# A change to a kernel

A Trainium2 kernel in raw Bass. Each change is traced through the code before it is run; then its result is given, and at the end why.

## The inputs

From the reference program:

~~~python
D_MODEL = 1024
BATCH = 1
SEQ = 512
DEPTH = 1
DEC_BATCH = 8
DEC_SEQ = 8
PAST_LEN = 2048
PAGE_SIZE = 128
ATT_WIDTH = D_MODEL // 2
SSM_WIDTH = D_MODEL - ATT_WIDTH
HEAD_DIM = 64
N_HEADS = ATT_WIDTH // HEAD_DIM
BRANCHES = ((128, 1), (512, 4), (2048, 16))
MAX_WINDOW = 2048
BLK = 128
SSM_GROUP = 16
N_SSM_GROUPS = SSM_WIDTH // SSM_GROUP
SSM_STATE = 64
DT_MIN = 0.001
DT_MAX = 0.1
PEER_HEADS = 8
N_KEYS = 128
N_EXPERTS = N_KEYS * N_KEYS
PEER_TOPK = 16
D_KEY = 256
PEER_BLOCK = 128
PLE_DIM = 256
ALPHA = (2 * DEPTH) ** 0.25
BETA = (8 * DEPTH) ** -0.25
LN_EPS = 1e-5
kernel_name = "hybrid_s5_dilated_peer_decoder_step"
~~~

The reference program's inputs, by name, type and shape:

~~~text
x_prompt: float32 [1, 512, 1024]
x_sample: float32 [8, 8, 1024]
cache_k: float32 [1, 8, 2048, 8, 64]
cache_v: float32 [1, 8, 2048, 8, 64]
state_ssm_re: float32 [1, 8, 32, 64]
state_ssm_im: float32 [1, 8, 32, 64]
p_prompt: float32 [1, 1, 512, 256]
p_sample: float32 [1, 8, 8, 256]
w_in: float32 [1, 1024, 2048]
b_in: float32 [1, 2048]
lam_re: float32 [1, 32, 64]
lam_im: float32 [1, 32, 64]
log_dt: float32 [1, 32]
ssm_b_re: float32 [1, 32, 64, 16]
ssm_b_im: float32 [1, 32, 64, 16]
ssm_c_re: float32 [1, 32, 16, 64]
ssm_c_im: float32 [1, 32, 16, 64]
ssm_d: float32 [1, 32, 16]
w_glu: float32 [1, 512, 512]
b_glu: float32 [1, 512]
g_att_out: float32 [1, 512]
g_ssm_out: float32 [1, 512]
w_out: float32 [1, 1024, 1024]
b_out: float32 [1, 1024]
ln1_g: float32 [1, 1024]
ln1_b: float32 [1, 1024]
w_pq: float32 [1, 1024, 2048]
sub_keys1: float32 [1, 128, 128]
sub_keys2: float32 [1, 128, 128]
peer_u: float32 [1, 16384, 1024]
peer_v: float32 [1, 16384, 1024]
w_ple: float32 [1, 256, 1024]
w_ple_gate: float32 [1, 1024, 1024]
ln2_g: float32 [1, 1024]
ln2_b: float32 [1, 1024]
~~~

## The kernel

This version passes the check below. Parts that the changes do not touch are left out, as marked.

~~~python
from contextlib import ExitStack
import numpy as np
import concourse.bass as bass
from concourse import mybir
F32 = mybir.dt.float32
U32 = mybir.dt.uint32
ALU = mybir.AluOpType
ACT = mybir.ActivationFunctionType
AX = mybir.AxisListType
P = 128
D = 1024
DC = D // P
AW = 512
CT = AW // P
NH, HD = 8, 64
SEQ, NB, NT = 512, 8, 8
# ... lines 17 to 19 left out
BLOCKS = QB + 1
# ... lines 21 to 25 left out
NK = COLD + 512
# ... lines 27 to 29 left out
PH, PK = 8, 16
EXP = PH * PK
NKEY = 128
ALPHA = 2.0 ** 0.25
EPS = 1e-5
RING = 8
HALF = RING // 2
PAIR = 2
TG = 32
SG = P // TG
STEPS = QB * EXP + EXP // 2
# ... lines 41 to 47 left out
def column(i, at, n):
    return slice(i * RING + at, i * RING + at + n) if isinstance(i, int) else bass.ds(i * RING + at, n)
def block_of(half_turn):
    return half_turn * HALF // EXP
def token_groups(h):
    b, at = divmod(h, 2 * EXP // RING)
    if b == QB:
        return [at] * HALF if at < 2 else [0, 1, 0, 1]
    if at in (0, 1, 30, 31):
# ... lines 57 to 61 left out
def spread_count(b):
    return 8 * b if b < BLOCKS else 8 * QB + 4
# ... lines 64 to 70 left out
                half_turn(i, x)
        h0 = h1 // 2 * 2
    for h in range(h0, h1):
        half_turn(h // 2, h % 2)
# ... lines 75 to 89 stand in the diff
        k = n - ATT_STEP
        now = [2 * k, 2 * k + 1] if 0 <= k < NH // 2 else []
        was = [2 * k - 2, 2 * k - 1] if 1 <= k <= NH // 2 else []
# ... lines 93 to 130 stand in the diff
NORM_AT = 18
LOOK_AT = 24
DECODE_AT = 64
DECODE_TURNS = 3
# ... lines 135 to 137 left out
GATE_AT = PICK_AT + 13
GATE_TURNS = 4
FINISHED = [2, 0, 1, 3, 4]
def order_of_work():
# ... lines 142 to 148 stand in the diff
        qb = two[0] // NH
        at[k] += [("scores", i) for i in two]
        at[k + 1] += [("bias", i) for i in two] + [("exps", i) for i in two] + [("turn_probs", i) for i in two]
        at[k + 2] += [("invert", i) for i in two] + [("copy_pt", i) for i in two] + [("values", i) for i in two]
        at[k + 3] += [("norm_out", i) for i in two]
        if two[1] % NH == NH - 1:
            at[k + 3] += [("squares", qb), ("turn_att", qb)]
            at[k + 4].append(("att_out", qb))
            at[k + 5].append(("keep_squares", qb))
    def pick(n, t):
        at[t + 1].append(("tops", *picks[n], 0))
        at[t + 2].append(("tops", *picks[n], 1))
        at[t + 3].append(("cross", *picks[n]))
        at[t + 4].append(("resolve", *picks[n]))
    def look(t, n):
        at[t] += [("ask", *picks[n])]
        at[t + 1] += [("ask_out", *picks[n])]
        at[t + 2] += [("match", *picks[n])]
        at[t + 3] += [("match_out", *picks[n])]
    for n in range(1, 4):
        pick(n, 6 * (n - 1))
        at[6 * (n - 1) + 5].append(("lay", *picks[n]))
    t = NORM_AT - 1
    at[t] += [("rms", 1), ("rms_root", 1)]
    for b in range(1, QB):
        u = t + 2 * (b - 1)
        if b == 1:
            at[u + 1].append(("rms_inverse", 1))
        at[u].append(("project", b, 0))
        at[u + 1] += [("residual_half", b, 0), ("project", b, 1)]
        at[u + 2] += [("residual_half", b, 1), ("root", b)]
        at[u + 3].append(("normal", b))
    at[LOOK_AT - 3].append(("turn", 1))
# ... lines 182 to 233 left out
    order = []
    turn = 0
    for n in range(total + 1):
        if at[n] or n % BLOCK_TURNS in (0, 2, 30, 31) or n == total:
            if n > turn:
                order.append(("experts", turn, n))
            turn = n
            order += at[n]
    return order + [("finish", QB)]
ORDER = order_of_work()
def build(nc, A):
    ctx = ExitStack()
    with ctx:
        def sb(name, shape, dt=F32):
            return ctx.enter_context(nc.sbuf_tensor(name, shape, dt))
        def sem(name):
            return ctx.enter_context(nc.semaphore(name))
        W = sb("W", [P, 4, 4096])
        R = sb("R", [P, 16384])
        E = sb("E", [P, 19456])
        Wf = W[:, :, :].rearrange("p a b -> p (a b)")
        def view(base, at, *dims):
            n = int(np.prod(dims))
            v = base[:, at:at + n]
            if len(dims) == 2:
                v = v.rearrange("p (a b) -> p a b", a=dims[0])
            if len(dims) == 3:
                v = v.rearrange("p (a b c) -> p a b c", a=dims[0], b=dims[1])
            return v
        ident = sb("ident", [P, P])
        iota = sb("iota", [P, PK])
        ones = sb("ones", [P, 2])
        cols = sb("cols", [P, 28])
        qcols = sb("qcols", [P, CT])
        ssq = sb("ssq", [P, 2, BLOCKS])
        mv = sb("mv", [P, BLOCKS, 2])
        rstd = sb("rstd", [P, BLOCKS])
        stats = sb("stats", [P, 12])
        lnrow = sb("lnrow", [P, 4])
# ... lines 273 to 278 stand in the diff
        uT = view(E, 7168, CT, SEQ)
        mixT = view(E, 5120, DC, SEQ)
        kT = view(E, 9216, CT, SEQ)
        vS = view(E, 11264, QB, AW)
        qS = view(E, 13312, CT, ST)
        kS = view(E, 13568, CT, ST)
# ... lines 285 to 292 stand in the diff
        junk_rest = view(E, 3584, AW // 2)
        hB = [view(E, D * b, D) for b in range(QB)] + [view(E, 13312, D)]
        hT = view(E, 4096, DC, P)
        mixS = view(E, 4096, DC, ST)
        keysT = view(E, 18688, 2, NKEY)
        tv = view(E, 18944, 4, PK)
        ti = view(E, 19008, 4, PK).bitcast(U32)
        sc = view(E, 19072, 2, PK)
        ci = view(E, 19104, 2, PK).bitcast(U32)
        cab = view(E, 19136, 2, 2 * PK).bitcast(U32)
        cabf = view(E, 19200, 2, 2 * PK)
        e12 = view(E, 19264, 2, 2 * PK)
        gx = view(E, 19328, 2, PK)
        gsm = view(E, 19360, 2)
# ... lines 307 to 326 stand in the diff
        tc = view(R, 0, SJ, P)
        ts = view(R, 2048, SJ, P)
        tm = view(R, 4096, 2, 4, P)
# ... lines 330 to 343 left out
        ring = [view(R, 2 * D * r, 2 * D) for r in range(RING)]
        xs = [view(Wf, 8192 + 1024 * i, SJ, ST) for i in range(2)]
        poolt1 = view(Wf, 10240, SJ, ST)
        poolt2 = view(Wf, 11264, SJ, ST)
        glu = view(Wf, 8192, CT, AW)
        wout_first = [view(Wf, 0, DC, 512), view(Wf, 4096, DC, 512)]
        wout = [view(E, 9216, DC, 512), view(E, 14592, DC, 512)]
        parts_of = [[view(Wf, 4096, DC, 512)] + [view(R, 4096 * i, DC, 512) for i in range(3)]]
        parts_of += [[view(Wf, 4096, DC, 512), view(E, 9216, DC, 512), view(E, 14592, DC, 512),
                      view(E, 5120, DC, 512)]] * (QB - 1)
        parts_of.append([view(Wf, 4096, DC, 512), view(E, 5120, DC, 512), view(E, 9216, DC, 512),
# ... lines 355 to 357 left out
        qblk = view(Wf, 4096, NB, CT, ST)
        sbias = view(Wf, 6144, NK + NB * ST)
# ... lines 360 to 375 left out
        bank = ctx.enter_context(nc.psum_tensor("bank", [P, 8, 512], F32))
# ... lines 377 to 386 left out
        in_gate, in_rows2, in_keys, in_fold = sem("in_gate"), sem("in_rows2"), sem("in_keys"), sem("in_fold")
        in_pq = [sem(f"in_pq{i}") for i in range(4)]
        ysem, outs, kv_left = sem("ysem"), sem("outs"), sem("kv_left")
        os_zero, so_copied, so_turned = sem("os_zero"), sem("so_copied"), sem("so_turned")
        put_done, bu_step, row_set = sem("put_done"), sem("bu_step"), sem("row_set")
# ... lines 392 to 395 left out
        proj_full = sem("proj_full")
# ... lines 397 to 400 left out
        sc_full, sc_biased, p_ready, p_turned, pt_ready, o_full, o_normed, inverted = (
            sem(n) for n in ("sc_full", "sc_biased", "p_ready", "p_turned", "pt_ready", "o_full", "o_normed",
                             "inverted"))
        at_full, at_done = sem("at_full"), sem("at_done")
        bu_full, bu_used, hs_ready, y_full, y_used = (
            sem(n) for n in ("bu_full", "bu_used", "hs_ready", "y_full", "y_used"))
        ones_set, qblk_zero, qblk_set = sem("ones_set"), sem("qblk_zero"), sem("qblk_set")
# ... lines 408 to 411 left out
        z_ready, glu_full, sig_ready, mixed, sq_full, ssq_ready = (
            sem(n) for n in ("z_ready", "glu_full", "sig_ready", "mixed", "sq_full", "ssq_ready"))
        out_full, out_used, var_ready, ln_root, h_ready = (
            sem(n) for n in ("out_full", "out_used", "var_ready", "ln_root", "h_ready"))
# ... lines 416 to 419 left out
        pq_full, pq_ready, s_full, s_ready, s_used = (
            sem(n) for n in ("pq_full", "pq_ready", "s_full", "s_ready", "s_used"))
# ... lines 422 to 425 left out
        landed = [sem(f"landed{r}") for r in range(RING)]
        y_var, y_root, y_made = sem("y_var"), sem("y_root"), sem("y_made")
        acc_used = sem("acc_used")
# ... lines 429 to 435 stand in the diff
            if kind == "v":
                wait_put(engine, PIECES.index(("v", b, 0)))
            else:
                wait_put(engine, PIECES.index((kind, c, 0 if b < 2 else 1)))
        def pbuf(i):
            return pbuf_first[:, i % 2, :] if i < NH else pbuf_rest[:, i % 2, :]
        def ptS(i):
            return pt_first[:, i % 2, :] if i < NH else pt_rest[:, i % 2, :]
        def atok(qb):
            return atok_first if qb == 0 else atok_rest
        def score_bank(i):
            return i % 2 if i < NH else 6 + i % 2
        def turn_bank(i):
            return 2 if i < NH else i % 2
        def o_of(i):
            return bank[:, 4 if i < NH else 2, HD * (i % 2):HD * (i % 2) + HD]
# ... lines 452 to 455 left out
        def _(sp):
            def load(dst, src, s):
                sp.dma_start(dst, src).then_inc(s, 16)
            def columns(w, c0, c1):
                return w.rearrange("p (c n) -> p c n", c=DC)[:, :, c0:c1]
            def eight(w):
                return w.rearrange("p (c n) -> p c n", c=DC)
# ... lines 463 to 476 left out
            load(W[:, PART_SLOT[0], :], A["w_in"][0], in_w[0])
            load(vrow, A["vrow"], in_vrow)
            load(W[:, PART_SLOT[1], :], A["w_in"][1], in_w[1])
# ... lines 480 to 495 stand in the diff
            sp.wait_ge(proj_full, len(PIECES))
            rows(0)
            load(rows1, A["rows1"], in_rows1)
            for b in range(BLOCKS):
# ... lines 500 to 513 stand in the diff
            load(wout[0], eight(A["w_out"][0]), in_out[0])
            load(wout[1], eight(A["w_out"][1]), in_out[1])
            sp.wait_ge(at_full, QB)
            sp.wait_ge(at_squared, QB)
# ... lines 518 to 522 left out
            load(parts_of[1][1], eight(A["w_pq"][1]), in_pq[1])
            sp.wait_ge(half_full, 2 * (QB - 1))
            load(parts_of[1][2], eight(A["w_pq"][2]), in_pq[2])
            load(parts_of[1][3], eight(A["w_pq"][3]), in_pq[3])
# ... lines 527 to 535 left out
            sp.wait_ge(pq_full, 4 * QB)
# ... lines 537 to 544 left out
            load(s_wout[0], eight(A["w_out"][0]), in_out[0])
# ... lines 546 to 555 left out
            sp.wait_ge(out_full, 2)
            load(parts_of[QB][1], eight(A["w_pq"][1]), in_pq[1])
            load(parts_of[QB][2], eight(A["w_pq"][2]), in_pq[2])
            sp.wait_ge(h_ready, BLOCKS)
            load(parts_of[QB][3], eight(A["w_pq"][3]), in_pq[3])
            sp.wait_ge(pq_full, 4 * QB + 2)
            load(w_gate[0], eight(A["w_gate"][0]), in_gate)
            load(rows2, A["rows2"], in_rows2)
            sp.wait_ge(pq_full, 4 * QB + 3)
            load(w_gate[1], eight(A["w_gate"][1]), in_gate)
            sp.wait_ge(pq_full, 4 * QB + 4)
            load(ple, A["w_ple"], in_gate)
            load(pT, A["pT"], in_gate)
            for n, b in enumerate(FINISHED):
                t0, m = tokens_of(b)
                sp.wait_ge(y_made, n + 1)
                sp.dma_start(A["y"][t0:t0 + m, :], ybuf[0:m]).then_inc(ysem, 16)
            sp.wait_ge(ysem, 16 * BLOCKS)
            sp.wait_ge(outs, 16 * 3)
        @block.gpsimd
        def _(pool):
# ... lines 577 to 633 left out
            with pool.Fori(0, STEPS // RING) as i:
                for half in range(2):
                    pool.wait_ge(staged, 2 * i + half + 1)
                    for s in range(HALF):
                        r = half * HALF + s
                        pool.wait_ge(slot_free, i * RING + (r + 1))
                        pool.sem_inc(granted, 1)
                        pool.indirect_dma_start(
                            ring[r], None, A["uv"],
                            bass.IndirectOffsetOnAxis(ap=stage[:, half, s:s + 1], axis=0),
                        ).then_inc(landed[r], 16)
        @block.tensor
        def _(pe):
            mm = nc.tensor.matmul
            def piece(n):
                kind, c, x = PIECES[n]
                part = "qkvu".index(kind)
                if n == 0:
                    pe.wait_ge(in_w_first, 16)
                    pe.wait_ge(in_x[0], 16)
                elif n == 1:
# ... lines 655 to 666 stand in the diff
                if kind == "v":
                    t0, m = tokens_of(c)
                    o = bank[0:m, piece_bank(n), :]
                    for k in range(DC):
                        mm(o, xT[:, k, t0:t0 + m], w[:, k, :], start=(k == 0), stop=False)
# ... lines 672 to 674 left out
                    last = mm(o, one_row[0:1, 0:m], vrow[0:1, :], start=False, stop=True)
                else:
                    for k in range(DC):
                        last = mm(bank[:, piece_bank(n), 0:WIDE], w[:, k, c * P:c * P + P],
                                  xT[:, k, x * WIDE:x * WIDE + WIDE], start=(k == 0), stop=(k == DC - 1))
                last.then_inc(proj_full, 1)
            def scores(i):
# ... lines 682 to 688 stand in the diff
                    pe.wait_ge(sc_biased, i - 1)
                mm(bank[:, score_bank(i), 0:P * (qb + 1)], qT[p0:p0 + 64, c, qb * P:qb * P + P],
                   kT[p0:p0 + 64, c, 0:P * (qb + 1)], start=True, stop=True).then_inc(sc_full, 1)
            def turn_probs(i):
                qb, _ = UNITS[i]
                pe.wait_ge(p_ready, i + 1)
                if i < NH:
# ... lines 696 to 699 left out
                if i == NH:
                    pe.wait_ge(pq_ready, 4)
                    pe.wait_ge(s_ready, 4)
# ... lines 703 to 706 left out
            def values(i):
# ... lines 708 to 711 left out
                for k in range(qb + 1):
                    last = mm(o_of(i), ptS(i)[:, k * P:k * P + P], vS[:, k, h * HD:h * HD + HD],
                              start=(k == 0), stop=(k == qb))
                last.then_inc(o_full, 1)
            def turn_att(qb):
                pe.wait_ge(o_normed, NH * (qb + 1))
                pe.wait_ge(pt_ready, NH * (qb + 1))
                if qb == 1:
                    pe.wait_ge(sums_taken, 1)
                if qb >= 2:
                    pe.wait_ge(at_done, qb)
# ... lines 723 to 726 left out
            def ssm_in(n, step):
                b, q = divmod(n, 4)
# ... lines 729 to 738 left out
                for x in range(2):
                    j = (step + x) % 4
                    r = slice(32 * j, 32 * j + 32)
                    last = mm(bank[:, 6 + x, j * P:j * P + P], Bt[r, q, x, :], uT[r, q, b * P:b * P + P],
# ... lines 743 to 747 left out
            def ssm_out(n):
                q = n % 4
                pe.wait_ge(hs_ready, n + 1)
# ... lines 751 to 757 stand in the diff
                        t = 4 * q + j
                        c = Csc[:, t, x // 2, :]
                        last = mm(bank[32 * j:32 * j + 32, 5, 0:P], c, turned[n % 2][x][:, j, :],
                                  start=(x == 0), stop=(x == 3), skip_group_check=True)
                last.then_inc(y_full, 1)
            def s_ssm_in():
                wait_put(pe, 2 * CT - 1)
                for x in range(2):
                    for t in range(SJ):
                        q, j = divmod(t, 4)
                        r = slice(32 * j, 32 * j + 32)
                        last = mm(bank[:, j, 256 * x + ST * q:256 * x + ST * q + ST], Bt[r, q, x, :], zS[r, q, :],
                                  start=True, stop=True)
                last.then_inc(sbu_full, 1)
# ... lines 772 to 778 stand in the diff
                            p0 = 32 * (j % 4)
                            last = mm(bank[p0:p0 + 32, 5, 256 + q * ST:256 + (q + 1) * ST], Craw[:, j, x, :],
# ... lines 781 to 787 stand in the diff
                    for k in range(CT):
                        last = mm(bank[:, 3, c * P:c * P + P], glu[:, k, c * P:c * P + P], uT[:, k, 0:P],
                                  start=(k == 0), stop=(k == CT - 1))
                last.then_inc(glu_full, 1)
            def glu_rest():
                pe.wait_ge(z_ready, 2)
                pe.wait_ge(ssq_ready, 1)
                pe.wait_ge(o_normed, NH)
                pe.wait_ge(bu_used, 4 * QB)
                for c in range(CT):
                    for k in range(CT):
                        last = mm(bank[:, 4 + c, 0:SEQ - P], glu[:, k, c * P:c * P + P], uT[:, k, P:SEQ],
                                  start=(k == 0), stop=(k == CT - 1))
                    last.then_inc(glu_full, 1)
            def sums_first():
                pe.wait_ge(mixed, 1)
                pe.wait_ge(ones_set, 1)
                pe.wait_ge(o_normed, NH)
                for c in range(CT):
                    last = mm(bank[:, 4, 2 * HD:2 * HD + 1], sq_first[:, c, :], ones[:, 0:1], start=(c == 0),
                              stop=(c == CT - 1))
                last.then_inc(sq_full, 1)
            def sums_rest():
                pe.wait_ge(mixed, 2)
                for b in range(1, QB):
                    for c in range(CT):
                        last = mm(bank[:, 3, b:b + 1], sq_rest[:, c, (b - 1) * P:b * P], ones[:, 0:1],
# ... lines 815 to 833 stand in the diff
                    pe.wait_ge(at_done, QB)
                    pe.wait_ge(mixed, 2)
                else:
# ... lines 837 to 839 left out
                for part in range(2):
                    for k in range(CT):
                        last = mm(bank[:, 6 + part, :], mixT[:, CT * part + k, b * P:b * P + P],
                                  wout[half][:, CT * part + k, :], start=(k == 0), stop=(k == CT - 1))
                last.then_inc(half_full, 1)
            def s_keys(b, n0, n1):
                for c in range(CT):
                    last = mm(bankf[0:ST, n0:n1], qblk[:, b, c, :], kcS[:, c, n0:n1],
                              start=(c == 0), stop=(c == CT - 1))
                return last
            def s_scores(b):
                pe.wait_ge(in_kc, 16 * (b + 1))
                if b == 0:
                    pe.wait_ge(qblk_set, 1)
                    pe.wait_ge(s_ready, 4 * QB)
# ... lines 855 to 858 left out
            def s_scores_rest(b):
                s_keys(b, FIRST_BANKS, NK)
                for c in range(CT):
                    last = mm(bankf[0:ST, NK:SK], qblk[:, b, c, :], kS[:, c, :],
# ... lines 863 to 914 left out
            def s_project(half):
# ... lines 916 to 924 left out
                if half == 1:
                    last.then_inc(out_full, 1)
            def turn_h(b, n):
# ... lines 928 to 933 left out
                if 1 <= n <= BLOCKS:
                    pe.wait_ge(pq_ready, 4 * n)
                    pe.wait_ge(s_ready, 4 * n)
# ... lines 937 to 947 left out
            def gate(b, half):
                t0, m = tokens_of(b)
                pe.wait_ge(ht_ready, BLOCKS + FINISHED.index(b) + 1)
# ... lines 951 to 958 left out
            def turn(b):
                turn_h(b, b)
            def ask(b, c):
# ... lines 962 to 965 left out
                if b == 0:
                    pe.wait_ge(in_pq[c], 16)
                elif b == 1 and c > 0:
                    pe.wait_ge(in_pq[c], 16 * 2)
                elif b == QB:
                    pe.wait_ge(in_pq[c], 16 * (2 if c == 0 else 3))
# ... lines 972 to 978 left out
                last.then_inc(pq_full, 1)
            def match(b, c):
# ... lines 981 to 985 left out
                if n >= 2:
                    pe.wait_ge(s_ready, n - 1)
# ... lines 988 to 992 left out
            def spread_h(b, x):
                pe.wait_ge(h_ready, b + 1)
                if b == 0:
                    pe.wait_ge(in_fold, 16)
                    pe.wait_ge(sig_ready, 1 + CT)
# ... lines 998 to 1008 left out
            def experts(h0, h1):
# ... lines 1010 to 1017 left out
                def half_turn(i, x):
                    js = token_groups(2 * i + x if isinstance(i, int) else h0)
                    for s in range(HALF):
                        r = HALF * x + s
                        p0 = TG * js[s]
                        pe.wait_ge(diagonal, i * RING + (r + 1))
# ... lines 1024 to 1032 left out
            parts = {"piece": piece, "ssm_in": ssm_in, "s_in": s_ssm_in, "scores": scores, "values": values,
# ... lines 1034 to 1044 left out
        def _(act):
# ... lines 1046 to 1057 left out
            def put(n):
                kind, c, x = PIECES[n]
# ... lines 1060 to 1062 left out
                act.wait_ge(proj_full, n + 1)
# ... lines 1064 to 1075 left out
                last.then_inc(put_done, 1)
# ... lines 1077 to 1093 left out
            def exps(i):
                qb, _ = UNITS[i]
                n = P * (qb + 1)
                act.wait_ge(sc_biased, i + 1)
                f(pbuf(i)[:, 0:n], pbuf(i)[:, 0:n], ACT.Exp, bias=small[:, i % 2:i % 2 + 1],
                  accum_out=small[:, 4 + i % 4:5 + i % 4]).then_inc(p_ready, 1)
            def copy_pt(i):
# ... lines 1101 to 1110 left out
                if h == 0 and qb >= 2:
                    act.wait_ge(at_full, qb)
                f(atok(qb)[:, h * HD:h * HD + HD], o_of(i), ACT.Copy,
                  scale=small[:, 12 + i % 4:13 + i % 4]).then_inc(o_normed, 1)
# ... lines 1115 to 1122 stand in the diff
                  accum_out=small[:, 9 + 2 * (qb % 2):10 + 2 * (qb % 2)]).then_inc(at_squared, 1)
            def att_out(qb):
                act.wait_ge(at_full, qb + 1)
                act.wait_ge(sc_full, NH * (qb + 1))
                for c in range(CT):
                    last = f(mixT[:, c, qb * P:qb * P + P], bank[:, at_bank(qb), c * P:c * P + P], ACT.Copy,
                             scale=cols[:, 16 + c:17 + c])
                last.then_inc(at_done, 1)
# ... lines 1131 to 1167 left out
            def rms_root(k):
# ... lines 1169 to 1171 left out
            def gelu(k):
                act.wait_ge(y_used, 4 if k == 0 else 4 * QB)
                z = uT[:, :, 0:P] if k == 0 else uT[:, :, P:SEQ]
                f(z, z, ACT.Gelu_apprx_tanh).then_inc(z_ready, 1)
            def gate_first():
                act.wait_ge(glu_full, 1)
                for c in range(CT):
                    last = f(sg_first[:, c, :], bank[:, 3, c * P:c * P + P], ACT.Sigmoid, bias=cols[:, 12 + c:13 + c])
                last.then_inc(sig_ready, 1)
            def gate_rest():
                act.wait_ge(hs_ready, 4 * QB)
                act.wait_ge(carried, 4 * QB)
                for c in range(CT):
                    act.wait_ge(glu_full, c + 2)
                    f(sg_rest[:, c, :], bank[:, 4 + c, 0:SEQ - P], ACT.Sigmoid,
                      bias=cols[:, 12 + c:13 + c]).then_inc(sig_ready, 1)
            def copy_ht(b, n):
                _, m = tokens_of(b)
                act.wait_ge(ht_full, n + 1)
                if 1 <= n <= BLOCKS:
                    act.wait_ge(pq_full, 4 * n)
                elif n > BLOCKS:
                    act.wait_ge(gate_full, 2 * (n - BLOCKS))
# ... lines 1195 to 1205 left out
            def turn(b):
                copy_ht(b, b)
            def ask_out(b, c):
                _, m = tokens_of(b)
                n = 4 * b + c
                act.wait_ge(pq_full, n + 1)
# ... lines 1212 to 1216 left out
            def match_out(b, c):
# ... lines 1218 to 1222 left out
                nc.scalar.copy(sS[n % 4][0:m].rearrange("p a b -> p (a b)"),
                               bank[0:m, (3, 1)[c % 2], :]).then_inc(s_ready, 1)
            def cross(b, c):
# ... lines 1226 to 1230 left out
            def lay(b, c):
# ... lines 1232 to 1249 left out
            def spread_h(b, x):
                if b == 0:
                    act.wait_ge(in_fold, 16)
# ... lines 1253 to 1257 left out
            def experts(h0, h1):
                b = block_of(h0)
                if (h1 + 1) * HALF < QB * EXP:
                    act.wait_ge(laid, (h1 + 1) * HALF // (2 * PK) + 1)
                else:
                    act.wait_ge(laid, 4 * BLOCKS)
                def half_turn(i, x):
                    for g in range(HALF // PAIR):
                        n = 4 * i + (2 * x + g + 1)
                        act.wait_ge(dotted, n)
                        if g == 1:
                            copy_stage(x, column(i, RING + x * HALF, HALF)).then_inc(staged, 1)
                        two = slice(g * PAIR, g * PAIR + PAIR)
                        f(gel[:, x, two], dots[:, x, two], ACT.Gelu_apprx_tanh).then_inc(gelued, 1)
# ... lines 1272 to 1277 left out
                        for s in range(g * PAIR, g * PAIR + PAIR):
                            f(wsel[:, x * HALF + s, :], fold[:, 0:TG], ACT.Copy,
                              scale=wts[:, x, s:s + 1]).then_inc(diagonal, 1)
# ... lines 1281 to 1287 left out
            def first_stage():
                act.wait_ge(laid, 1)
                for half in range(2):
                    copy_stage(half, slice(half * HALF, half * HALF + HALF)).then_inc(staged, 1)
# ... lines 1292 to 1294 left out
            parts = {"piece": put, "tm": set_tm, "s_in": copy_ssm_in, "exps": exps, "norm_out": norm_out,
# ... lines 1296 to 1306 left out
        def _(dve):
# ... lines 1308 to 1386 left out
            def add_bias(i):
# ... lines 1388 to 1397 left out
                tsc(small[:, i % 2:i % 2 + 1], small[:, 2 + i % 2:3 + i % 2], -1.0, None, ALU.mult).then_inc(sc_biased, 1)
# ... lines 1399 to 1402 left out
            def keep_squares(qb):
                dve.wait_ge(at_done, qb + 1)
# ... lines 1405 to 1448 left out
            def skip_term(n):
                b, q = divmod(n, 4)
                dve.wait_ge(y_full, n + 1)
                stt(uT[:, q, b * P:b * P + P], uT[:, q, b * P:b * P + P], cols[:, 24 + q:25 + q],
                    bank[:, 5, 0:P], ALU.mult, ALU.add).then_inc(y_used, 1)
            def s_set():
                dve.wait_ge(pq_full, 4 * QB)
# ... lines 1456 to 1499 left out
            def s_scale():
                dve.wait_ge(sq_full, 3)
                link(nc.vector.tensor_copy(ssq[0:ST, :, QB], bank[0:ST, 3, 0:2]))
                tsc(ssq[0:ST, :, QB:BLOCKS], ssq[0:ST, :, QB:BLOCKS], 1.0 / AW, EPS, ALU.mult, ALU.add).then_inc(
                    ssq_ready, 1)
            def s_skip_term():
# ... lines 1506 to 1510 left out
            def product_first():
                dve.wait_ge(sig_ready, 1)
# ... lines 1513 to 1516 left out
                last.then_inc(mixed, 1)
            def product_rest():
                dve.wait_ge(sig_ready, 1 + CT)
# ... lines 1520 to 1523 left out
                last.then_inc(mixed, 1)
# ... lines 1525 to 1527 left out
            def rms(k):
# ... lines 1529 to 1535 left out
            def rms_inverse(k):
# ... lines 1537 to 1539 left out
            def alpha():
                tsc(alpha_id, ident[:, :], ALPHA, None, ALU.mult).then_inc(alpha_set, 1)
            def best16(v, i, x, m):
                link(nc.vector.max(v[:, 0:8], x))
                nc.vector.max_index(i[:, 0:8], v[:, 0:8], x)
                link(nc.vector.match_replace(sw[0:m, 0:x.shape[1]], v[:, 0:8], x, NEG))
                link(nc.vector.max(v[:, 8:16], sw[0:m, 0:x.shape[1]]))
                return nc.vector.max_index(i[:, 8:16], v[:, 8:16], sw[0:m, 0:x.shape[1]])
            def tops(b, c, half):
                _, m = tokens_of(b)
                n = 4 * b + c
                if half == 0:
                    dve.wait_ge(s_ready, n + 1)
                for j in range(2 * half, 2 * half + 2):
                    last = best16(tv[0:m, j, :], ti[0:m, j, :], sS[n % 4][0:m, j, :], m)
# ... lines 1555 to 1558 left out
            def cross(b, c):
# ... lines 1560 to 1562 left out
                for e in range(2):
                    a = tv[0:m, 2 * e, :].unsqueeze(2).broadcast_to([m, PK, PK])
                    d = tv[0:m, 2 * e + 1, :].unsqueeze(1).broadcast_to([m, PK, PK])
                    link(tt(cand[0:m, e, :].rearrange("p (a b) -> p a b", b=PK), a, d, ALU.add))
                    link(best16(sc[0:m, e, :], ci[0:m, e, :], cand[0:m, e, :], m))
                tt(gx[0:m], sc[0:m], sc[0:m, :, 0:1].broadcast_to([m, 2, PK]), ALU.subtract).then_inc(gx_ready, 1)
            def resolve(b, c):
                _, m = tokens_of(b)
# ... lines 1571 to 1583 stand in the diff
                if n >= 1:
                    dve.wait_ge(laid, n)
                stt(eg[0:m, 0, :], e12[0:m, 0, :], float(NKEY), e12[0:m, 1, :], ALU.mult, ALU.add)
                dve.wait_ge(gexp_done, n + 1)
                link(nc.vector.tensor_reduce(gsm[0:m], gx[0:m], AX.X, ALU.add))
                link(nc.vector.reciprocal(gsm[0:m], gsm[0:m]))
                if n == 4 * BLOCKS - 1:
                    nc.vector.memset(egall[:, 0, STEPS:STEPS + RING], 0.0)
                tt(eg[0:m, 1, :].rearrange("p (a b) -> p a b", b=PK), gx[0:m],
                   gsm[0:m].unsqueeze(2).broadcast_to([m, 2, PK]), ALU.mult).then_inc(picked, 1)
            def residual(b):
# ... lines 1595 to 1600 left out
                dve.wait_ge(out_full, n + 1)
                link(stt(hB[b][0:m, :], bankf[0:m, 0:D], ssq[0:m, 0, b:b + 1], hB[b][0:m, :], ALU.mult, ALU.add))
                stt(hB[b][0:m, :], bankf[0:m, D:2 * D], ssq[0:m, 1, b:b + 1], hB[b][0:m, :],
# ... lines 1604 to 1627 left out
            def normal(b):
# ... lines 1629 to 1660 left out
            def sum_of(b):
                _, m = tokens_of(b)
                dve.wait_ge(slot_free, RING + (EXP * (b + 1) if b < QB else STEPS))
# ... lines 1664 to 1667 left out
            def finish(b):
# ... lines 1669 to 1677 left out
                else:
                    tt(ybuf[0:m], sum_of(b), gp[0:m, n % 2, :], ALU.add).then_inc(acc_used, 1)
# ... lines 1680 to 1689 left out
                tt(ybuf[0:m], ybuf[0:m], rows2[0:m, 1, :], ALU.add).then_inc(y_made, 1)
            link(nc.vector.memset(mv[:, :, :], 1.0))
            parts = {"scan": scan, "skip_term": skip_term, "bias": add_bias, "invert": invert,
# ... lines 1693 to 1712 left out
def spread(v):
# ... lines 1714 to 1718 left out
def layouts(i):
# ... lines 1720 to 1722 left out
    order = cache_order()
# ... lines 1724 to 1729 left out
    a["w_pq"] = tiles(sq["w_pq"][0], 4)
# ... lines 1731 to 1766 left out
    sb = np.full((NH, NT, NK + NB * ST), -1.0e30, np.float32)
# ... lines 1768 to 1773 left out
    a["fold"] = np.tile(np.eye(TG, dtype=np.float32), (SG, SG))
# ... lines 1775 to 1781 left out
    A = {n: nc.dram_tensor("d_" + n, v.shape, mybir.dt.from_np(v.dtype), kind="ExternalInput").ap() for n, v in arrays.items()}
    made = {"y": (TOK, D), "k_out": (P, CT, TOK), "v_out": (TOK, AW), "stp_out": (P, 2, SJ), "sts_out": (P, 2, SJ, NB)}
    for n, shape in made.items():
        A[n] = nc.dram_tensor("d_" + n, shape, F32, kind="ExternalOutput").ap()
# ... lines 1786 to 1797 left out
~~~

## The check

Each version is built for the chip and then run in the instruction-level simulator with its race detector on. The run must end, and the outputs must be finite and agree with the reference within bounds. A version can fail by a data race, a semaphore race, a deadlock, NaN or inf, wrong values, a read of memory that it has not written, or a refusal by the build. The simulator fills memory that was never written with NaN and refuses most reads of bytes that still belong to an earlier tile.

## Change 1, to the kernel above

~~~diff
--- before.py
+++ after.py
@@ -75,15 +75,15 @@
 def tokens_of(b):
     return b * P, (P if b < QB else ST)
 PART_SLOT = [0, 1, 3, 2]
-PIECES = [(kind, c, x) for kind in "uqk" for x in range(2) for c in range(CT)] + [("v", b, 0) for b in range(BLOCKS)]
-LAST_WIDE = 6 * CT
-ATT_STEP = 8
+PIECES = ([("u", c, x) for x in range(2) for c in range(CT)] + [(kind, c, 0) for kind in "qk" for c in range(CT)]
+          + [("v", 0, 0)] + [(kind, c, 1) for kind in "qk" for c in range(CT)] + [("v", b, 0) for b in range(1, BLOCKS)])
+FIRST_V = 4 * CT
+ATT_STEP = 5
 UNITS = [(qb, h) for qb in range(QB) for h in range(NH)]
 def order_of_front():
     steps = 4 * QB
-    pieces = {n: [2 * CT + 2 * n, 2 * CT + 2 * n + 1] for n in range(2 * CT)}
-    pieces[ATT_STEP - 1].append(LAST_WIDE)
-    pieces.update({ATT_STEP - 1 + b: [LAST_WIDE + b] for b in range(1, BLOCKS)})
+    pieces = {n: [2 * CT + 2 * n, 2 * CT + 2 * n + 1] for n in range(9)}
+    pieces.update({n: [2 * CT + 9 + n] for n in range(9, 12)})
     order = [("piece", n) for n in range(2 * CT)] + [("tm", 0), ("tm", 1)]
     order += [("ssm_in", 0, s) for s in range(4)] + [("s_in",)]
     for n in range(steps + 1):
@@ -93,38 +93,45 @@
         p = pieces.get(n, [])
         following = [("ssm_in", n + 1, s) for s in range(4)] if n + 1 < steps else []
         order += [("scores", i) for i in now] + [("bias", i) for i in now] + [("exps", i) for i in now]
+        parts = [("project_first", 2 * (n - 12) + i) for i in range(2)] if n in (12, 13) else []
         order += [("values", i) for i in was] + [("piece", x) for x in p[0:1]] + following[0:1]
         order += [("norm_out", i) for i in was]
+        if n == 12:
+            order += [("sums_first",)]
         if n < steps:
             order.append(("scan", n))
-        order += [("turn_probs", i) for i in now[0:1]] + following[1:2]
+        order += [("turn_probs", i) for i in now[0:1]] + parts[0:1] + following[1:2]
         order += [("invert", i) for i in now] + [("copy_pt", i) for i in now[0:1]]
         order += [("piece", x) for x in p[1:]] + following[2:3]
         if n >= 1:
             order.append(("ssm_out", n - 1))
-        order += [("turn_probs", i) for i in now[1:2]] + [("copy_pt", i) for i in now[1:2]] + following[3:4]
+        order += [("turn_probs", i) for i in now[1:2]] + [("copy_pt", i) for i in now[1:2]]
+        order += parts[1:2] + following[3:4]
         if n >= 1:
             order.append(("skip_term", n - 1))
         if n + 2 < steps:
             order.append(("tm", n + 2))
-        if n == 5:
+        if n == 4:
             order.append(("gelu", 0))
+        if n == 8:
+            order += [("s_ssm_out",), ("s_skip_term",)]
+        if n == 9:
+            order += [("squares", 0), ("turn_att", 0), ("att_out", 0)]
         if n == 10:
-            order += [("s_ssm_out",), ("s_skip_term",)]
+            order += [("keep_squares", 0), ("glu_first",), ("gate_first",)]
+        if n == 11:
+            order.append(("product_first",))
         if n == 12:
-            order += [("squares", 0), ("turn_att", 0), ("att_out", 0), ("glu_first",), ("gate_first",),
-                      ("product_first",)]
+            order += [("rms", 0), ("rms_root", 0), ("rms_inverse", 0)]
         if n == 13:
-            order += [("keep_squares", 0), ("sums_first",), ("rms", 0), ("rms_root", 0), ("project_first",),
-                      ("rms_inverse", 0)]
-    order += [("gelu", 1), ("residual", 0), ("root", 0), ("normal", 0), ("glu_rest",), ("gate_rest",),
-              ("turn", 0), ("ask", 0, 0), ("ask_out", 0, 0), ("match", 0, 0), ("match_out", 0, 0),
-              ("ask", 0, 1), ("ask_out", 0, 1), ("match", 0, 1), ("match_out", 0, 1), ("free", 2),
-              ("spread", 0, 0), ("spread", 0, 1)]
-    for c in (2, 3):
-        order += [("ask", 0, c), ("ask_out", 0, c), ("match", 0, c), ("match_out", 0, c), ("free", 2)]
-    order += [("tops", 0, 0, 0), ("tops", 0, 0, 1), ("cross", 0, 0), ("resolve", 0, 0), ("lay", 0, 0), ("first_stage",),
-              ("alpha",)]
+            order += [("residual", 0), ("root", 0), ("normal", 0)]
+        if n == 14:
+            order += [("turn", 0), ("ask", 0, 0), ("ask_out", 0, 0), ("match", 0, 0), ("match_out", 0, 0)]
+    order += [("gelu", 1), ("glu_rest",), ("gate_rest",), ("tops", 0, 0, 0), ("tops", 0, 0, 1), ("cross", 0, 0),
+              ("resolve", 0, 0), ("lay", 0, 0), ("first_stage",), ("alpha",)]
+    order += [("ask", 0, 1), ("free", 2, 1), ("ask", 0, 2), ("free", 2, 2), ("ask_out", 0, 1), ("ask_out", 0, 2),
+              ("match", 0, 1), ("spread", 0, 0), ("spread", 0, 1), ("match_out", 0, 1), ("ask", 0, 3), ("free", 2, 3),
+              ("ask_out", 0, 3), ("match", 0, 2), ("match_out", 0, 2), ("match", 0, 3), ("match_out", 0, 3)]
     return order
 FRONT = order_of_front()
 BLOCK_TURNS = 2 * EXP // RING
@@ -142,7 +149,7 @@
     picks = [(b, c) for b in range(BLOCKS) for c in range(4)]
     total = 2 * STEPS // RING
     at = [[] for _ in range(total + 1)]
-    at[0] += [("product_rest",), ("sums_rest",), ("free", 2)]
+    at[0] += [("product_rest",), ("sums_rest",), ("free", 2, 0)]
     at[1].append(("take_sums",))
     for k in range((QB - 1) * NH // 2):
         two = [NH + 2 * k, NH + 2 * k + 1]
@@ -273,6 +280,7 @@
         lam = sb("lam", [P, 3, SJ])
         sm = sb("sm", [P, 20, SJ])
         small = sb("small", [P, 16])
+        tif = sb("tif", [P, 4, PK])
         h0 = sb("h0", [P, 2, SJ, NB])
         xT = view(E, 0, DC, TOK)
         qT = view(E, 5120, CT, SEQ)
@@ -285,8 +293,8 @@
         zS = view(E, 13824, CT, ST)
         vSs = view(E, 14080, AW)
         pbias = view(E, 14592, NH, SEQ)
-        sg_first = view(E, 3072, CT, P)
-        sq_first = view(E, 3584, CT, P)
+        sg_first = view(Wf, 10240, CT, P)
+        sq_first = view(Wf, 10752, CT, P)
         pbuf_rest = view(E, 1024, 2, SEQ)
         pt_rest = view(E, 2048, 2, SEQ)
         atok_rest = view(E, 3072, AW)
@@ -307,20 +315,19 @@
         eg = view(E, 19362, 2, 2 * PK)
         hrep = view(Wf, 0, SG, D)
         wsel = view(Wf, 8192, RING, TG)
-        cand = view(Wf, 8448, 2, 256)
-        oh = view(Wf, 8960, 2 * PK, PK)
-        sw = view(Wf, 8960, 256)
-        egall = view(Wf, 9472, 2, STEPS + 2 * RING)
-        sS = [view(Wf, 10656 + 512 * i, 4, NKEY) for i in range(2)] + [
+        egall = view(Wf, 8448, 2, STEPS + 2 * RING)
+        alpha_id = view(Wf, 9632, P)
+        dots = view(Wf, 9760, 2, HALF)
+        gel = view(Wf, 9768, 2, HALF)
+        wts = view(Wf, 9776, 2, HALF)
+        stage = view(Wf, 9784, 2, HALF).bitcast(U32)
+        fold = view(Wf, 9792, P)
+        sS = [view(Wf, 10240 + 512 * i, 4, NKEY) for i in range(2)] + [
             view(Wf, 14336 + 512 * i, 4, NKEY) for i in range(2)]
-        ybuf = view(Wf, 10656, D)
-        alpha_id = view(Wf, 11680, P)
-        tif = view(Wf, 11808, 4, PK)
-        dots = view(Wf, 11872, 2, HALF)
-        gel = view(Wf, 11880, 2, HALF)
-        wts = view(Wf, 11888, 2, HALF)
-        stage = view(Wf, 11896, 2, HALF).bitcast(U32)
-        fold = view(Wf, 11904, P)
+        ybuf = view(Wf, 10240, D)
+        cand = view(Wf, 11264, 2, 256)
+        oh = view(Wf, 11776, 2 * PK, PK)
+        sw = view(Wf, 11776, 256)
         rows1 = view(Wf, 12288, 3, D)
         keep = [view(Wf, 12288, D), view(Wf, 13312, D)]
         qpT = view(Wf, 15360, 2, 512)
@@ -429,7 +436,7 @@
         half_full, half_used, at_squared = sem("half_full"), sem("half_used"), sem("at_squared")
         sums_taken, rms_root_done = sem("sums_taken"), sem("rms_root_done")
         def piece_bank(n):
-            return n % 4 if n <= LAST_WIDE else 3
+            return n % 4 if n <= FIRST_V else 3
         def wait_put(engine, n):
             engine.wait_ge(put_done, n + 1)
         def wait_made(engine, kind, c, b):
@@ -480,16 +487,15 @@
             load(W[:, PART_SLOT[2], :], A["w_in"][2], in_w[2])
             load(pbias, A["pbias"], in_pb)
             load(keysT, A["keysT"], in_keys)
-            sp.wait_ge(proj_full, 4 * CT)
+            sp.wait_ge(proj_full, FIRST_V + 1 + CT)
             load(wout_first[0], eight(A["w_out"][0]), in_out[0])
-            sp.wait_ge(proj_full, LAST_WIDE)
+            sp.wait_ge(proj_full, FIRST_V + 1 + 2 * CT)
             load(wout_first[1], eight(A["w_out"][1]), in_out[1])
             wait_made(sp, "k", CT - 1, QB - 1)
             sp.dma_start(A["k_out"][:, :, 0:SEQ], kT).then_inc(kv_left, 16)
             sp.dma_start(A["k_out"][:, :, SEQ:TOK], kS).then_inc(kv_left, 16)
             sp.wait_ge(sy_full, 1)
             load(glu, A["glu"], in_glu)
-            load(fold, A["fold"], in_fold)
             sp.wait_ge(sx_ready, 1)
             for c in range(2):
                 sp.dma_start(A["sts_out"][:, c], xs_last[c]).then_inc(outs, 16)
@@ -500,14 +506,16 @@
                 wait_made(sp, "v", 0, b)
                 t0, n = tokens_of(b)
                 sp.dma_start(A["v_out"][t0:t0 + n, :], vS[0:n, b, :] if b < QB else vSs[0:n]).then_inc(kv_left, 16)
+            sp.wait_ge(out_full, 1)
+            load(parts_of[0][0], eight(A["w_pq"][0]), in_pq[0])
             sp.wait_ge(at_done, 1)
             sp.wait_ge(carried, 4 * QB)
             sp.dma_start(A["stp_out"], sm[:, 14:16, :]).then_inc(outs, 16)
             sp.wait_ge(y_full, 4 * QB)
             for c in (1, 2, 3):
                 load(parts_of[0][c], eight(A["w_pq"][c]), in_pq[c])
-            sp.wait_ge(out_full, 1)
-            load(parts_of[0][0], eight(A["w_pq"][0]), in_pq[0])
+            sp.wait_ge(glu_full, 1 + CT)
+            load(fold, A["fold"], in_fold)
             sp.wait_ge(o_full, len(UNITS))
             sp.wait_ge(sc_biased, len(UNITS))
             sp.wait_ge(kv_left, 16 * (BLOCKS + 2))
@@ -655,12 +663,14 @@
                     pe.wait_ge(in_w[3], 16)
                 elif n == CT:
                     pe.wait_ge(in_x[1], 16)
-                elif n in (2 * CT, 4 * CT, 6 * CT):
+                elif n in (2 * CT, 3 * CT, FIRST_V):
                     pe.wait_ge(in_w[part], 16)
-                if 4 <= n <= LAST_WIDE:
+                if 4 <= n <= FIRST_V:
                     wait_put(pe, n - 4)
-                elif n > LAST_WIDE:
+                elif n > FIRST_V:
                     wait_put(pe, n - 1)
+                if n == len(PIECES) - 1:
+                    pe.wait_ge(sig_ready, 1)
                 if n == 2 * CT:
                     pe.wait_ge(sbu_used, 2)
                 w = W[:, PART_SLOT[part], :].rearrange("p (c n) -> p c n", c=DC)
@@ -682,7 +692,7 @@
                 qb, h = UNITS[i]
                 p0, c = 64 * (h % 2), h // 2
                 if i == 0:
-                    wait_put(pe, LAST_WIDE)
+                    wait_put(pe, FIRST_V)
                 if i == NH:
                     pe.wait_ge(sig_ready, 1 + CT)
                 if i >= 2:
@@ -751,7 +761,7 @@
                 pe.wait_ge(im_turned, n + 1)
                 if n >= 1:
                     pe.wait_ge(y_used, n)
-                if n == 10:
+                if n == 8:
                     pe.wait_ge(sy_used, 1)
                 for x in range(4):
                     for j in range(4):
@@ -772,7 +782,7 @@
             def s_ssm_out():
                 pe.wait_ge(sx_ready, 1)
                 pe.wait_ge(craw_set, 1)
-                pe.wait_ge(y_used, 10)
+                pe.wait_ge(y_used, 8)
                 for q in range(CT):
                     for x in range(2):
                         for j in range(4 * q, 4 * q + 4):
@@ -781,7 +791,7 @@
                                       xs[x][:, j, :], start=(x == 0), stop=(x == 1), skip_group_check=True)
                 last.then_inc(sy_full, 1)
             def glu_first():
-                wait_put(pe, len(PIECES) - 1)
+                wait_put(pe, len(PIECES) - 2)
                 pe.wait_ge(in_glu, 16)
                 pe.wait_ge(z_ready, 1)
                 for c in range(CT):
@@ -815,19 +825,24 @@
                                   start=(c == 0), stop=(c == CT - 1))
                 last.then_inc(sq_full, 1)
                 pe.wait_ge(sq_full, 2)
-            def free(n):
+            def free(n, c):
+                if c:
+                    pe.wait_ge(pq_full, c + 1)
                 pe.sem_inc(slot_free, n)
-            def project_first():
-                pe.wait_ge(sc_biased, NH)
-                pe.wait_ge(sig_ready, 1)
-                pe.wait_ge(at_done, 1)
-                for half in range(2):
+            def project_first(n):
+                half, part = divmod(n, 2)
+                if n == 0:
+                    pe.wait_ge(sc_biased, NH)
+                    pe.wait_ge(at_done, 1)
+                    pe.wait_ge(mixed, 1)
+                    wait_put(pe, len(PIECES) - 1)
+                if part == 0:
                     pe.wait_ge(in_out[half], 16)
-                    for part in range(2):
-                        for k in range(CT):
-                            last = mm(bank[:, 2 * part + half, :], mixT[:, CT * part + k, 0:P],
-                                      wout_first[half][:, CT * part + k, :], start=(k == 0), stop=(k == CT - 1))
-                last.then_inc(out_full, 1)
+                for k in range(CT):
+                    last = mm(bank[:, 2 * part + half, :], mixT[:, CT * part + k, 0:P],
+                              wout_first[half][:, CT * part + k, :], start=(k == 0), stop=(k == CT - 1))
+                if n == 3:
+                    last.then_inc(out_full, 1)
             def project(b, half):
                 n = 2 * (b - 1) + half
                 if n == 0:
@@ -1115,8 +1130,6 @@
             def squares(qb):
                 act.wait_ge(o_normed, NH * (qb + 1))
                 junk = junk_first if qb == 0 else junk_rest
-                if qb == 0:
-                    act.wait_ge(put_done, len(PIECES))
                 link(f(junk, atok(qb)[:, 0:AW // 2], ACT.Square,
                        accum_out=small[:, 8 + 2 * (qb % 2):9 + 2 * (qb % 2)]))
                 f(junk, atok(qb)[:, AW // 2:AW], ACT.Square,
@@ -1571,13 +1584,13 @@
                 n = 4 * b + c
                 cif = ci[0:m].rearrange("p a b -> p (a b)")
                 tsc(cab[0:m, 0, :], cif, 4, None, ALU.logical_shift_right)
-                nc.vector.tensor_copy(tif[0:m], ti[0:m])
+                nc.vector.tensor_copy(tif[0:m, :, :], ti[0:m])
                 link(tsc(cab[0:m, 1, :], cif, 15, None, ALU.bitwise_and))
                 link(nc.vector.tensor_copy(cabf[0:m], cab[0:m]))
                 for x in range(2):
                     sel = cabf[0:m, x, :].unsqueeze(2).broadcast_to([m, 2 * PK, PK])
                     link(tt(oh[0:m], sel, iota[0:m, :].unsqueeze(1).broadcast_to([m, 2 * PK, PK]), ALU.is_equal))
-                    key = tif[0:m].rearrange("p (h x) a -> p h x a", x=2)[:, :, x, :]
+                    key = tif[0:m, :, :].rearrange("p (h x) a -> p h x a", x=2)[:, :, x, :]
                     o4 = oh[0:m].rearrange("p (h k) a -> p h k a", k=PK)
                     link(tt(o4, o4, key.unsqueeze(2).broadcast_to([m, 2, PK, PK]), ALU.mult))
                     link(nc.vector.tensor_reduce(e12[0:m, x, :], oh[0:m], AX.X, ALU.add))
~~~

### Trace

1. Hunks in order.
 - PIECES is reordered, FIRST_V = 16 replaces LAST_WIDE, and ATT_STEP becomes 5.
 - order_of_front is rescheduled.
 - `free` gets a second argument, also in at[0].
 - `tif` becomes its own tensor.
 - sg_first and sq_first move from E to Wf 10240 and 10752.
 - egall, alpha_id, dots, gel, wts, stage, fold, sS, ybuf, cand, oh and sw move inside Wf.
 - piece_bank takes the new limit.
 - SP thresholds change; the fold and parts_of[0][0] loads move.
 - piece waits change and one on sig_ready is added; scores(0) waits for FIRST_V.
 - s_ssm_out and ssm_out go from 10 to 8; glu_first waits for one piece fewer.
 - project_first is split in four.
 - squares loses a put_done wait; tif indexing changes.

2. Piece numbers: u is 0..7, q half 0 is 8..11, k half 0 is 12..15, v0 is 16, q half 1 is 17..20, k half 1 is 21..24, v1..v4 are 25..28. Is each issued once? `[2 * CT + 2 * n, ...]` gives 8,9 at n=0, 16,17 at n=4, 24,25 at n=8; `2 * CT + 9 + n` gives 26, 27, 28 at n=9..11. All 29 appear, ascending. Weight waits at 8, 12 and 16 meet the first q, k and v.

3. Piece banks: 16 uses bank 0, and 17..28 use bank 3. Piece 16 waits for put 12, which used bank 0. Piece 17 waits for put 16, and puts rise in order, so put 15 (bank 3) is drained. Scores at n=5 use banks 0 and 1 after `wait_put(pe, FIRST_V)`, which covers 13 and 14 too. q and k columns 0..127 lie in half 0, and v0 is piece 16. Unit 7 runs at n=8 and its values at n=9.

4. Weight overwrites: q is in slot 0 and its last piece is 20, so proj_full 21 = FIRST_V+1+CT. k is in slot 1, last piece 24, so 25. Both thresholds are exact. k_out waits for put 24, the last k half.

5. glu_first at n=10 writes bank 3 after put 27. Does piece 28 destroy it? At n=11 it waits `sig_ready, 1`, given by gate_first after its reads. gate_first precedes put 28 on ScalarE, and glu_first precedes piece 28 on TensorE, so there is no cycle. glu itself is loaded after sy_full, now produced at n=8.

6. s_ssm_out at n=8 waits y_used 8; skip_term(7) is earlier in that step. ssm_out(8) is issued at n=9 and waits sy_used, given by s_skip_term at n=8. Bank 5 alternates without a cycle. gelu(0) at n=4 follows skip_term(3), which gives y_used 4.

7. sg_first and sq_first lie over poolt1 (10240..11263). Who is last there? gate_first follows in_glu, sy_full and sx_ready. Pool lines are left out, so the last use of poolt1 rests on sx_ready covering it. The old E placement lay in xT, which piece 28 still reads; the move avoids that.

8. att_out(0) at n=9 writes mixT columns 0..127 of chunks 0..3, the bytes of qT. It waits sc_full 8, so all block-0 readers are done; q half 1 writes only later columns. product_first touches only block 0 of uT, while ssm_in by then reads later blocks.

9. project_first writes banks 0, 2, 1, 3. Banks 0 and 1 need sc_biased 8; bank 2 is covered by at_done, since turn_att waited pt_ready 8; bank 3 needs gate_first read (mixed 1) and put 28 (`wait_put(pe, len(PIECES) - 1)`). At n=12 both hold, as piece 28 was at n=11. out_full rises at part 3, n=13, before residual(0). sums_first waits mixed 1, given at n=11.

10. SP order: proj_full 29, rows, v_out, then `out_full, 1` and the Wf 4096 load for ask(0,0) at n=14. Nothing on SP before this needs step 14. R parts still wait y_full 16. No cycle shows.

11. New Wf sizes: wsel ends at 8448, egall 2*592 = 1184 ends at 9632, alpha_id 9760, four 8-word buffers to 9792, fold 9920; sS ends at 11264, cand 11776, oh 12288. None overlap except sw in oh and ybuf over sS, as earlier. glu covers 8192..10239. Can lay or alpha overwrite glu while glu_rest reads it? resolve waits gexp_done, made on ScalarE by cross after gate_rest, which waited glu_full 5. lay follows picked and alpha follows resolve on VectorE. The fold DMA waits `glu_full, 1 + CT`. Closed. sS[0] at n=14 overwrites sg_first only after mixed, out_full, h_ready and the query chain.

12. free: w_pq part 1 is R 0..4095, slots 0 and 1; `pq_full, c + 1` is 2 after ask 1. Parts 2 and 3 free slots 2..5, and at[0] frees 6 and 7; the sum remains 8. Gathers take slots in count order, so none lands on weights still being read. Putting the wait in front matters, since a sequencer increment alone would not show matmul completion.

13. ask(0,1) and ask(0,2) now stand together before their copies. Copies are on ScalarE, so a wait for pq_ready can be met. match(0,1) follows ask(0,2), and match(0,2) needs s_ready 1, available from n=14. Does a PE spread wait for match_out(0,1), which now follows it on ScalarE? Those lines are left out. The same holds for turn_h's first trip, now ahead of glu_rest; the visible waits on pq_ready and s_ready suggest it shares query banks, away from 4..7, but prove nothing.

14. squares(0) at n=9 no longer waits for all puts. Keeping the wait would hang ScalarE, whose pieces 26..28 come later. The line defining junk_first is left out; if it lay in xT or the v weights, pieces 26..28 would collide. The printed E views of that region do not include it, so no fault is shown.

15. Space: the three big tensors take 52224 words per partition. The small ones printed total 859 words, and tif adds 64: 53147 words, 212588 bytes, against about 212,800. Padding the small ones to 32 bytes gives 52224 + 960 = 53184 words, 212736 bytes, still below. Any tensor in left-out lines could change that. tif is written by the copy in resolve before its reads, all on VectorE after link.

16. Weighing: the printed counts, banks and overlaps all close. The riskiest new access is lay and alpha writing inside glu, closed by gate_rest's wait on glu_full before cross makes gexp_done. Remaining doubt is junk_first, the spread waits and the tight space. The forecast is a pass, with a data race at junk_first as the leading alternative.

Verdict before the run: it passes the check (chance of passing: 69 in 100).

### Result

The version failed with a data race.

~~~text
PsumBankConflict: PSUM bank conflict (core 0): Activation READ(bank) and the earlier PE WRITE(bank) both use PSUM bank 3, partitions 0-31, and nothing orders them: the earlier instruction is PE instruction #931 and engine Activation is only synchronized with PE instructions through #921.
Prior Instruction I-1764 :  PE Matmult out=[dt.float32@bank_set+1538:[[4096, 128], [1, 1]]] in=[dt.float32@ones_set:[[2, 128], [1, 1]], dt.float32@R_set+14848:[[16384, 128], [1, 128]]] start_tensor_calc=False stop_tensor_calc=False tile_size=(128, 128) tile_position=(0, 0) 
Current Instruction I-5839 : ACT TensorCopy wait:S[s_full]>=3 out=[dt.float32@W_set+14336:[[16384, 128], [1, 512]]] in=[dt.float32@bank_set+1536:[[4096, 128], [1, 512]]]  update:S[s_ready]++1
~~~

## Trying a fix

ScalarE's whole-bank read of bank 3 (offset 1536, 512 words) waits `s_full` >= 3 and fills `W` at 14336, which is `sS[2]`: `match_out(0, 2)`. The earlier PE write at 1538, weights in `R`, moving operand `ones`, is `sums_rest` at `b` = 2. `sums_rest` waits only for `mixed` 2. Before the change, `product_rest` followed `resolve(0, 0)`, whose `gexp_done` likely came from ScalarE's `cross(0, 0)`, behind all four `match_out` calls. The new tail moves `cross` and `resolve` ahead of `ask(0, 1)`, so `mixed` 2 no longer covers the later copies. A repair can order them before `sums_rest`. Waiting there for `s_ready` 4 restores the whole old guarantee, including ScalarE's spread copies; 3 would cover only the named read. Other reuses of the query banks wait themselves, as `turn_probs(NH)` does.

~~~diff
--- before.py
+++ after.py
@@ -819,4 +819,5 @@
                 last.then_inc(sq_full, 1)
             def sums_rest():
+                pe.wait_ge(s_ready, 4)
                 pe.wait_ge(mixed, 2)
                 for b in range(1, QB):
~~~

`s_ready` reaches 4 after ScalarE's last front read of banks 3 and 1, so the sums find bank 3 drained. `match(0, 3)` precedes `sums_rest` on TensorE and `match_out(0, 3)` belongs to the front on ScalarE, so no cycle shows. All increments come from ScalarE in order, so the count does not race. Remaining risk lies in left-out lines: another ordering formerly given by the late `cross`, or a fault hidden later in the run. Chance of passing: 77 in 100.

The patched version passed the check.

The run confirms that the wait on `s_ready` removes the reported conflict and adds no deadlock; the patched version was not run on a chip. It is a cure, not a quieting. Bank 3 needs only 3, so 4 gives up the overlap of `sums_rest` with `match_out(0, 3)`. "3 would cover only the named read" is false: in ScalarE's order it also covers the spread copies. The `gexp_done` source was a guess.

## Why change 1 failed

The deciding rule, no unordered access by two engines to one bank and quadrant, comes from the message and the Trainium skill's "PSUM — Partial Sum Buffer". Before the change a second path likely protected these lines too: `ask_out(0, 3)` stood behind `match_out(0, 2)`, and `match(0, 3)` likely waits for the copy that `ask_out(0, 3)` makes (that line is left out; its printed wait on `s_ready` asks only for 2). By that page a chip is exposed: an overlap raises `PSUM_COLLISION` and mostly returns wrong data to the reader.

The trace in hindsight. Step 13 examined the regrouped tail mainly for waits that can be met: "Copies are on ScalarE, so a wait for pq_ready can be met." It never asked what had ordered the copies before the next writer of their bank, and no step visited `sums_rest`. The front's last lines, `at[0]`, `(3, 1)[c % 2]` and `bank[:, 3, b:b + 1]` would have shown the gap. Step 16's "banks and overlaps all close" is therefore false.

Step 14 says that pieces 26..28 come after `squares`. Piece 26 is in `p[0:1]` at n=9, ahead of `squares`, so only 27 and 28 follow. Its suspected `junk_first` collision is no fault that the check found: the patched version passes with those lines unchanged. The sums of step 15 (859, 53147, 53184 words) recount correctly.

To carry over. When a schedule change moves one engine's PSUM evacuations past other work on that engine, list each bank's next writer, including work after the reordered section, and find the wait that covers the last read. A queue order that used to stand in for a wait may go away with the move.
